# A change to a kernel

A Trainium2 kernel in raw Bass. Each change is traced through the code before it is run; then its result is given, and at the end why.

## The inputs

From the reference program:

~~~python
D_MODEL = 1024
BATCH = 1
SEQ = 256
DEPTH = 2
HEAD_DIM = 64
SB_HEADS = (3 * D_MODEL) // (8 * HEAD_DIM)
FOX_HEADS = (3 * D_MODEL) // (8 * HEAD_DIM)
SB_DIM = SB_HEADS * HEAD_DIM
FOX_DIM = FOX_HEADS * HEAD_DIM
POOL_WINDOWS = (2, 4, 8, 16)
POOL_DIM = D_MODEL // 4
POOL_GROUP = POOL_DIM // len(POOL_WINDOWS)
MIX_DIM = SB_DIM + FOX_DIM + POOL_DIM
SPLIT_POINTS = [SB_DIM, 2 * SB_DIM, 3 * SB_DIM,
                3 * SB_DIM + FOX_DIM, 3 * SB_DIM + 2 * FOX_DIM, 3 * SB_DIM + 3 * FOX_DIM,
                3 * SB_DIM + 3 * FOX_DIM + FOX_HEADS]
C_IN = 3 * SB_DIM + 3 * FOX_DIM + FOX_HEADS + POOL_DIM
Q_BLOCK = 128
MEM_LEN = 256
XA_HEADS = 4
XA_HEAD_DIM = D_MODEL // XA_HEADS
D_FF = ((8 * D_MODEL // 3 + 255) // 256) * 256
N_EXPERTS = 8
TOP_K = 2
MOE_BLOCK = 256
N_DENSE = (DEPTH + 1) // 2
N_MOE = DEPTH // 2
EPS = 1e-6
kernel_name = 'hymba_sb_fox_pool_moe_trunk'
_drawn_inputs = setup_inputs
def setup_inputs(seed: int = 0) -> dict:
    key = jax.random.key(seed)
    ks = jax.random.split(key, 26)
    f32 = jnp.float32
    def nrm(k, shape, fan_in):
        return jax.random.normal(k, shape, f32) * (fan_in ** -0.5)
    def gain(k, shape):
        return 1.0 + 0.05 * jax.random.normal(k, shape, f32)
    return {
        'x': jax.random.normal(ks[0], (BATCH, SEQ, D_MODEL), f32),
        'mem': jax.random.normal(ks[1], (BATCH, MEM_LEN, D_MODEL), f32),
        'mix_norm_pre': gain(ks[2], (DEPTH, D_MODEL)),
        'mix_norm_post': gain(ks[3], (DEPTH, D_MODEL)),
        'w_in': nrm(ks[4], (DEPTH, D_MODEL, C_IN), D_MODEL),
        'b_forget': 2.0 + 0.5 * jax.random.normal(ks[5], (DEPTH, FOX_HEADS), f32),
        'pool_w': nrm(ks[6], (DEPTH, len(POOL_WINDOWS), POOL_GROUP, POOL_GROUP), POOL_GROUP),
        'pool_scale': 1.0 + 0.1 * jax.random.normal(ks[7], (DEPTH, POOL_DIM), f32),
        'w_out': nrm(ks[8], (DEPTH, MIX_DIM, D_MODEL), MIX_DIM),
        'xa_norm_pre': gain(ks[9], (DEPTH, D_MODEL)),
        'xa_norm_post': gain(ks[10], (DEPTH, D_MODEL)),
        'mem_norm': gain(ks[11], (DEPTH, D_MODEL)),
        'xa_wq': nrm(ks[12], (DEPTH, D_MODEL, D_MODEL), D_MODEL),
        'xa_wkv': nrm(ks[13], (DEPTH, D_MODEL, 2 * D_MODEL), D_MODEL),
        'xa_wo': nrm(ks[14], (DEPTH, D_MODEL, D_MODEL), D_MODEL),
        'ffn_norm_pre': gain(ks[15], (DEPTH, D_MODEL)),
        'ffn_norm_post': gain(ks[16], (DEPTH, D_MODEL)),
        'dense_w_gate': nrm(ks[17], (N_DENSE, D_MODEL, D_FF), D_MODEL),
        'dense_w_up': nrm(ks[18], (N_DENSE, D_MODEL, D_FF), D_MODEL),
        'dense_w_down': nrm(ks[19], (N_DENSE, D_FF, D_MODEL), D_FF),
        'router_w': nrm(ks[20], (N_MOE, D_MODEL, N_EXPERTS), D_MODEL),
        'moe_w_gate': nrm(ks[21], (N_MOE, N_EXPERTS, D_MODEL, D_FF), D_MODEL),
        'moe_w_up': nrm(ks[22], (N_MOE, N_EXPERTS, D_MODEL, D_FF), D_MODEL),
        'moe_w_down': nrm(ks[23], (N_MOE, N_EXPERTS, D_FF, D_MODEL), D_FF),
    }
def setup_inputs(seed=0):
    import zlib
    import numpy as np
    out = dict(_drawn_inputs(seed))
    spreads = {}
    factors = {}
    for name, (base, spread) in spreads.items():
        noise = np.random.default_rng([zlib.crc32(name.encode()), seed]).standard_normal(out[name].shape)
        drawn = base * np.exp(spread * noise) if base else spread * noise
        out[name] = __import__('jax').numpy.asarray(drawn.astype(out[name].dtype))
    for name, factor in factors.items():
        out[name] = (out[name] * factor).astype(out[name].dtype)
    return out
~~~

## The kernel

This version passes the check below. Parts that the changes do not touch are left out, as marked.

~~~python
from contextlib import ExitStack, nullcontext
import numpy as np
import concourse.bass as bass
from concourse import mybir
ALU = mybir.AluOpType
ACT = mybir.ActivationFunctionType
AX_X = mybir.AxisListType.X
F32 = mybir.dt.float32
F32R = mybir.dt.float32r
I32 = mybir.dt.int32
U32 = mybir.dt.uint32
P = 128
D = 1024
SEQ = 256
DEPTH = 2
KT = D // P
TT = SEQ // P
HD = 64
HEADS = 6
# ... lines 20 to 27 left out
EXPERTS = 8
# ... lines 29 to 32 left out
BANKS = 8
LOW = -1.0e30
TRI = P + SEQ
# ... lines 36 to 42 left out
HALF_BLOCK = P // 2
# ... lines 44 to 67 left out
C_IDENT, C_TRI, C_NEG, C_ONES = 0, 128, 256, 384
C_STRICT, C_MIN, C_CAUSAL = 640, 1024, 1408
C_IOTA, C_INV, C_EPS, C_TWICE, C_FOLD, C_END = 1792, 2048, 2560, 2561, 2689, 2817
# ... lines 71 to 92 left out
def build(nc, a, out, consts_dram):
    with ExitStack() as ctx:
        def sb(name, shape, dt=F32):
            return ctx.enter_context(nc.sbuf_tensor(name, shape, dt))
        def sem(name):
            return ctx.enter_context(nc.semaphore(name))
        banks = ctx.enter_context(nc.psum_tensor("banks", [P, BANKS, HALF], F32))
# ... lines 100 to 103 left out
        rows = sb("rows", [P, 2, 2 * KT * SEQ], F32R)
        res = sb("res", [P, TT, D])
# ... lines 106 to 111 left out
        count_i = sb("count_i", [P, EXPERTS], I32)
        topi = sb("topi", [P, TT, 8], U32)
        poolw = sb("poolw", [P, DEPTH, 2, P])
        w_forget = sb("w_forget", [P, DEPTH, KT, HEADS])
        with ExitStack() as before_experts:
            xn = before_experts.enter_context(nc.sbuf_tensor("xn", [P, TT, D], F32))
            phase = before_experts.enter_context(nc.sbuf_tensor("phase", [P, 9 * D], F32))
        xn_low = sb("xn_low", [P, TT, D], F32R)
        xn_high = sb("xn_high", [P, TT, D], F32R)
# ... lines 121 to 126 left out
        ones = cst[:, C_ONES:C_ONES + SEQ]
        strict = cst[:, C_STRICT:C_STRICT + TRI]
        low_min = cst[:, C_MIN:C_MIN + TRI]
        causal = cst[:, C_CAUSAL:C_CAUSAL + TRI]
        iota = cst[:, C_IOTA:C_IOTA + SEQ]
# ... lines 132 to 143 left out
        def plain(t):
            return t.bitcast(F32)
# ... lines 146 to 168 left out
        gpre = after_heads[:, 0:D]
# ... lines 170 to 190 left out
        logits = view(small, 32, TT, 8)
        top = view(small, 48, TT, 8)
        topf = view(small, 64, TT, 8)
        first = view(small, 80, TT, 8)
        second = view(small, 96, TT, 8)
        chosen = view(small, 112, TT, 8)
        gate = view(small, 144, TT, 8)
        rank = view(small, 160, TT, 8)
        gap = view(small, 192, TT)
        egap = view(small, 194, TT)
        gate1 = view(small, 196, TT)
        gate2 = view(small, 198, TT)
# ... lines 203 to 205 left out
        up_to_half = view(small, 304, 8)
        past_half = view(small, 312, 8)
# ... lines 208 to 219 left out
        dve_step = sem("dve_step")
        pool_step = sem("pool_step")
        tile_full = sem("tile_full")
# ... lines 223 to 246 left out
        gpre_in, router_ready = sem("gpre_in"), sem("router_ready")
        row_gained, row_high, row_low = sem("row_gained"), sem("row_high"), sem("row_low")
# ... lines 249 to 252 left out
        gap_ready, gap_exp = sem("gap_ready"), sem("gap_exp")
        chosen_ready = sem("chosen_ready")
        rank_full, rank_ready = sem("rank_full"), sem("rank_ready")
        place_ready, place_g_ready = sem("place_ready"), sem("place_g_ready")
        gathered, x_ready = sem("gathered"), sem("x_ready")
        spread_full, spread_ready = sem("spread_full"), sem("spread_ready")
        sum_full, sum_added = sem("sum_full"), sem("sum_added")
# ... lines 260 to 262 left out
        def after(layer, stage):
            return tile(layer, stage, COUNT[stage] - 1) + 1
# ... lines 265 to 276 left out
        def wait_used(eng, layer, c, r):
# ... lines 278 to 283 left out
            if p < PIECES:
                stage, i = PIECE_TILES[p]
                eng.wait_ge(tile_full, tile(layer, stage, i + 1) + 1)
# ... lines 287 to 292 left out
        def split_tile(layer, stage, i):
# ... lines 294 to 298 left out
            for j in range(2):
                d = 2 * i + j
                g = GAIN_OF[stage] + KT * layer + d
                high, low = (mix_high, mix_low) if stage == "xaT" else (x_high, x_low)
# ... lines 303 to 347 left out
        def tokens_of(eng, e):
            return eng.value_load(count_i[0:1, e:e + 1], min_val=0, max_val=SEQ)
        def experts(eng, name, do):
            for e in range(EXPERTS):
                tokens = tokens_of(eng, e)
                eng.br_cond(tokens < HALF_BLOCK + 1, f"{name}_one{e}", f"{name}_more{e}")
                with nc.body(f"{name}_one{e}", valid_engines=[eng.engine]):
                    ahead = do(e, 1)
# ... lines 356 to 375 left out
        def _(sp):
# ... lines 377 to 396 left out
            def columns(c, src):
# ... lines 398 to 469 left out
        def _(pool):
            steps = [0]
            def chain(ins):
                steps[0] += 1
                ins.then_inc(pool_step, 1)
                pool.wait_ge(pool_step, steps[0])
# ... lines 476 to 488 left out
            for layer in range(DEPTH):
                wait_moved(pool, after(layer, "mixT"))
                chain(pool.memset(flat_xn[:, 0:(HEADS + 1) * SEQ], 0.0))
                for h in range(HEADS):
                    chain(pool.tensor_scalar(decay_q[32:32 + HEADS, h, :], ones[32:32 + HEADS, :],
                                             ident[32:32 + HEADS, 32 + h:33 + h], None, ALU.mult))
                pool.memset(decay_k[0:HEADS, :], 1.0).then_inc(decay_set, 1)
                pool.wait_ge(decay_set, layer + 1)
                chain(pool.memset(u_pad[:, :, 0:PAD], 0.0))
                wait_moved(pool, after(layer, "u"))
                for c in range(2):
                    u = u_pad[:, c, :]
                    end = PAD + SEQ
                    def wider(dst, src, shift):
                        lo = 2 * shift - 1
                        chain(pool.tensor_tensor(dst[:, lo:end], src[:, lo:end], src[:, lo - shift:end - shift], ALU.add))
# ... lines 505 to 509 left out
                    for half, src in enumerate((run_a, run_b)):
                        rows = slice(64 * half, 64 * half + 64)
                        chain(pool.tensor_tensor(pool_r[rows, c, :], src[rows, PAD:end], inv_count[rows, c, :], ALU.mult))
                        ins = pool.tensor_tensor(pool_r[rows, c, :], pool_r[rows, c, :], u[rows, PAD:end], ALU.subtract)
                        chain(ins)
                pool.engine_nop().then_inc(pool_ready, 1)
# ... lines 516 to 529 stand in the diff
                    g = gate[:, t, e:e + 1]
                    wide = place_g[:, t, :].rearrange("p (b h s) -> p b h s", b=2, h=2)
                    slots = iota.rearrange("p (b h s) -> p b h s", b=2, h=2)
                    pool.tensor_scalar(wide[:, :, 0, :], slots[:, :, 0, :], rank[:, t, e:e + 1], g, ALU.is_equal, ALU.mult)
                    for b in range(2):
                        ins = pool.tensor_scalar(wide[:, b, 1, :], slots[:, b, 1, :], rank_twice[:, b, t, e:e + 1], g,
                                                 ALU.is_equal, ALU.mult)
                    ins.then_inc(place_g_ready, 1)
            def places(e):
                pool.wait_ge(gathered, KT * e)
                for t in range(TT):
                    pool.tensor_scalar(place[:, t, :], iota, rank[:, t, e:e + 1], chosen[:, t, e:e + 1],
                                       ALU.is_equal, ALU.mult).then_inc(place_ready, 1)
            pool.wait_ge(rank_ready, 2)
            for e in range(EXPERTS):
                gated_places(e)
                if e + 1 < EXPERTS:
                    places(e + 1)
        @block.scalar
        def _(act):
            steps = [0]
            def chain(ins):
                steps[0] += 1
                ins.then_inc(act_step, 1)
                act.wait_ge(act_step, steps[0])
            def move(out_, in_, scale=1.0):
                return act.activation(out_, in_, ACT.Copy, scale=scale)
            def split(layer, c, r=0):
                wait_used(act, layer, c, r)
                act.wait_ge(raw_in[c % RAW], (r + c // RAW + 1) * (16 * PIECE_DMAS))
                move(w_high[:, c % SPLIT, :], raw[:, c % RAW, :]).then_inc(high_ready, 1)
            def rms(n, src, arrived):
                for t in range(TT):
                    arrived(t)
                    act.activation(xn[:, t, :], src[:, t, :], ACT.Square,
# ... lines 565 to 568 left out
                pair = slice(2 * n, 2 * n + 2)
                chain(act.activation(stats[:, 1, pair], stats[:, 0, pair], ACT.Ln, bias=eps, scale=1.0 / D))
                act.activation(stats[:, 2, pair], stats[:, 1, pair], ACT.Exp, scale=-0.5).then_inc(rms_ready, 1)
# ... lines 572 to 577 left out
                rms(norm(layer, 2 * q), h_res, arrived)
            def post(layer, q):
                def arrived(t):
                    if q < 2:
                        wait_moved(act, after(layer, ("out", "xo")[q]))
                    elif layer == 0:
# ... lines 584 to 590 stand in the diff
                if splits(layer, stage):
                    act.wait_ge(tile_full, n + 1)
                    for dst, src, gain, _ in split_tile(layer, stage, i):
                        ins = move(dst, src, gain)
                    ins.then_inc(tile_high, 1)
                elif MOVER[n] == 0:
                    act.wait_ge(tile_full, n + 1)
                    plain_tile(move, layer, stage, i).then_inc(tile_act, 1)
            def memory(layer):
                rms(norm(layer, 0) + 1, mem_n, lambda t: act.wait_ge(mem_in, 16 * (layer + 1)))
            def take_all(layer, stage, start=0, stop=BANKS, last_split=True):
# ... lines 602 to 612 left out
            def heads(layer):
                for i in range(HEADS + 2):
# ... lines 615 to 626 left out
                    if 1 <= i <= HEADS:
                        j, n = i - 1, HEADS * layer + i - 1
                        act.wait_ge(sb_logw, n + 1)
                        act.activation(sb_w[:, j % 2, :], sb_w[:, j % 2, :], ACT.Exp).then_inc(sb_wt, 1)
                        act.wait_ge(fox_turned, n + 1)
                        move(fox_pT[:, j % 2, :], banks[:, 5, 0:TRI]).then_inc(fox_pt, 1)
                    if i >= 2 and i % 2 == 1:
                        pair = (i - 3) // 2
                        act.wait_ge(sb_out, HEADS * layer + 2 * pair + 2)
                        move(mix_high[:, pair, :], banks[:, 7, 0:SEQ]).then_inc(sb_high, 1)
                        act.wait_ge(fox_out, HEADS * layer + 2 * pair + 2)
                        move(mix_high[:, PAIRS + pair, :], banks[:, 6, 0:SEQ]).then_inc(fox_high, 1)
            def xa_heads(layer):
                for i in range(XH + 2):
# ... lines 641 to 650 left out
                    if 1 <= i <= XH:
                        j, n = i - 1, XH * layer + i - 1
                        act.wait_ge(xa_turned, n + 1)
                        move(x_pT[:, j % 2, :], banks[:, 2 + j % 2, :]).then_inc(xa_pt, 1)
# ... lines 655 to 659 left out
            def turned(n, blocks):
                act.wait_ge(hidden_turned, n + 1)
                move(hT_high[:, :, 0:blocks * P], turned_bank[:, :, 0:blocks * P]).then_inc(hT_half, 1)
# ... lines 663 to 675 left out
            def take_output(layer, c, r, y, blocks):
                act.wait_ge(mixed, r * RAW + (c + 1 - before_mixer(layer)))
                move(*halves_of_output(y, blocks)[0]).then_inc(y_act, 1)
# ... lines 679 to 687 left out
            def take_gathered(e, tokens, columns, at):
                def some(groups):
                    for d in columns:
                        act.wait_ge(gathered, KT * e + d + 1)
                        dst = rows[:, e % 2, d * 2 * SEQ:(d + 1) * 2 * SEQ].rearrange("p (s h) -> p h s", h=2)
                        src = banks[:, at(d), :].rearrange("p (h s) -> p h s", h=2)
                        some_slots = slice(0, groups * HALF_BLOCK)
                        move(dst[:, :, some_slots], src[:, :, some_slots]).then_inc(x_ready, 1)
                with act.If(tokens < HALF_BLOCK + 1):
                    some(1)
                with act.Else():
                    some(GROUPS)
            def ahead(c):
                c += SPLIT
                if c < c_moe + MIXER * EXPERTS:
                    wait_mixed(act, c - SPLIT)
                    act.wait_ge(raw_in[c % RAW], (c // RAW + 1) * (16 * PIECE_DMAS))
                    move(w_high[:, c % SPLIT, :], raw[:, c % RAW, :]).then_inc(high_ready, 1)
            def expert(e, groups):
# ... lines 707 to 713 left out
                def take_silu(s):
                    if stacked:
                        act.wait_ge(gate_whole, WIDE_STEPS * e + s + 1)
                    else:
                        wait_mixed(act, piece(e, "gate", s, of_step(s) - 1))
# ... lines 719 to 721 left out
                def take_turned(s):
                    act.wait_ge(hidden_turned, step_at(e, s) + 1)
                    src = turned_of(s, blocks)
                    move(eT_high[:, 0:2 * of_step(s), 0:blocks * P], src).then_inc(hT_half, 1)
# ... lines 726 to 768 left out
                move(*halves_of_output(y_sb, blocks)[0]).then_inc(y_act, 1)
# ... lines 770 to 772 left out
            for layer in range(DEPTH):
# ... lines 774 to 776 left out
                if layer == 0:
                    act.wait_ge(tile_full, 1)
                    move(gcols[:, :], banks[:, 0, 0:G_ROWS]).then_inc(tile_act, 1)
# ... lines 780 to 786 left out
                wait_moved(act, after(layer, "f"))
# ... lines 788 to 807 left out
                take_all(layer, "xo", last_split=False)
                post(layer, 1)
                split_behind(layer, "xo")
                pre(layer, 2)
                take_all(layer, "ffT")
                c = first_piece(layer) + PIECES
# ... lines 814 to 826 stand in the diff
            for t in range(TT):
                act.wait_ge(h_ready, TT * (3 * DEPTH - 1) + t + 1)
                act.dma_start(out[0, t * P:(t + 1) * P, :], h_res[:, t, :]).then_inc(out_done, 16)
            act.wait_ge(out_done, TT * 16)
        @block.vector
        def _(dve):
            steps = [0]
            def chain(ins):
                steps[0] += 1
                ins.then_inc(dve_step, 1)
                dve.wait_ge(dve_step, steps[0])
            def inv_rms(n, t):
                return stats[:, 2, 2 * n + t:2 * n + t + 1]
            def pre(layer, q):
                n = norm(layer, 2 * q)
                dve.wait_ge(rms_ready, n + 1)
                for t in range(TT):
                    dve.tensor_scalar(xn[:, t, :], h_res[:, t, :], inv_rms(n, t), None, ALU.mult).then_inc(xn_ready, 1)
            def post(layer, q):
                n, p = norm(layer, 2 * q + 1), 3 * layer + q
                dve.wait_ge(gpost_in, 16 * (p + 1))
                for t in range(TT):
                    dve.wait_ge(squared, TT * n + t + 1)
                    dve.tensor_tensor(res[:, t, :], res[:, t, :], gpost, ALU.mult).then_inc(gained, 1)
                dve.wait_ge(gained, TT * (p + 1))
                dve.wait_ge(rms_ready, n + 1)
                for t in range(TT):
                    dve.scalar_tensor_tensor(out=h_res[:, t, :], in0=res[:, t, :], scalar=inv_rms(n, t),
                                             in1=h_res[:, t, :], op0=ALU.mult, op1=ALU.add).then_inc(h_ready, 1)
            def move(out_, in_, scale=1.0):
                return dve.tensor_scalar(out_, in_, scale, None, ALU.mult)
            def low(out_, in_, high, gain=None):
                if gain is None:
                    return dve.tensor_tensor(out_, in_, plain(high), ALU.subtract)
                return dve.scalar_tensor_tensor(out=out_, in0=in_, scalar=gain, in1=plain(high), op0=ALU.mult,
                                                op1=ALU.subtract)
            def split(layer, c, r=0):
                dve.wait_ge(high_ready, r * RAW + (c + 1))
                low(w_low[:, c % SPLIT, :], raw[:, c % RAW, :], w_high[:, c % SPLIT, :]).then_inc(low_ready, 1)
            def take(layer, stage, i):
# ... lines 867 to 872 left out
                elif MOVER[n] == 1:
                    dve.wait_ge(tile_full, n + 1)
                    plain_tile(move, layer, stage, i).then_inc(tile_dve, 1)
            def memory(layer):
                n = norm(layer, 0) + 1
                dve.wait_ge(rms_ready, n + 1)
                for t in range(TT):
                    dve.tensor_scalar(mem_n[:, t, :], mem_n[:, t, :], inv_rms(n, t), None, ALU.mult).then_inc(mem_ready, 1)
# ... lines 881 to 892 left out
            def decay(layer):
                fl, fa, fc = (forget[0:HEADS, r, :] for r in range(3))
                wait_moved(dve, after(layer, "f"))
# ... lines 896 to 903 left out
                dve.tensor_scalar(decay_k[32:32 + HEADS, :], fc, -1.0, None, ALU.mult).then_inc(decay_ready, 1)
            def heads(layer):
                for i in range(HEADS + 2):
                    if i < HEADS:
# ... lines 908 to 915 left out
                        dve.tensor_scalar(fox_nmax[:, i % 2, :], fox_max[:, i % 2, :], -1.0, None,
                                          ALU.mult).then_inc(fox_masked, 1)
# ... lines 918 to 920 left out
                        dve.tensor_tensor(sb_keep[:, i % 2, :], sb_keep[:, i % 2, :], strict, ALU.mult).then_inc(sb_kept, 1)
# ... lines 922 to 933 left out
                    if i >= 2 and i % 2 == 1:
                        pair = (i - 3) // 2
                        dve.wait_ge(sb_high, PAIRS * layer + pair + 1)
                        low(mix_low[:, pair, :], banks[:, 7, 0:SEQ], mix_high[:, pair, :]).then_inc(sb_mix, 1)
                        dve.wait_ge(fox_high, PAIRS * layer + pair + 1)
                        low(mix_low[:, PAIRS + pair, :], banks[:, 6, 0:SEQ], mix_high[:, PAIRS + pair, :]).then_inc(fox_mix, 1)
            def xa_heads(layer):
                for i in range(XH + 2):
                    if i < XH:
# ... lines 943 to 946 left out
                        dve.tensor_scalar(x_nmax[:, i % 2, :], x_max[:, i % 2, :], -1.0, None, ALU.mult).then_inc(xa_max, 1)
# ... lines 948 to 960 left out
            def product(c, r, n, blocks):
# ... lines 962 to 964 left out
                dve.tensor_tensor(hidden.rearrange("p b f -> p (b f)")[:, cols],
                                  silu_g.rearrange("p b f -> p (b f)")[:, cols],
                                  banks[:, 5, cols], ALU.mult).then_inc(hidden_ready, 1)
            def turned(n, blocks):
                dve.wait_ge(hT_half, n + 1)
                low(*(t[:, :, 0:blocks * P] for t in (hT_low, turned_bank, hT_high))).then_inc(hT_ready, 1)
# ... lines 971 to 979 left out
            def take_output(layer, c, r, y, blocks):
                dve.wait_ge(mixed, r * RAW + (c + 1 - before_mixer(layer)))
                move(*halves_of_output(y, blocks)[1]).then_inc(y_dve, 1)
            def find_places(e):
                for t in range(TT):
                    dve.tensor_scalar(place[:, t, :], iota, rank[:, t, e:e + 1], chosen[:, t, e:e + 1],
                                      ALU.is_equal, ALU.mult).then_inc(place_ready, 1)
# ... lines 987 to 994 left out
            def ahead(c):
                c += SPLIT
                if c < c_moe + MIXER * EXPERTS:
                    dve.wait_ge(high_ready, c + 1)
                    low(w_low[:, c % SPLIT, :], raw[:, c % RAW, :], w_high[:, c % SPLIT, :]).then_inc(low_ready, 1)
            def add_share(e, i):
# ... lines 1001 to 1007 stand in the diff
                    dve.wait_ge(silu_ready, step_at(e, s) + 1)
                    if stacked:
                        dve.wait_ge(up_whole, WIDE_STEPS * e + s + 1)
                    else:
                        wait_mixed(dve, piece(e, "up", s, of_step(s) - 1))
                    both, at = inner[:, 0:blocks, 0:width(s)], bank_of(1, s, 0, blocks)
                    dve.tensor_tensor(both, both, banks[:, at:at + blocks, 0:width(s)], ALU.mult).then_inc(hidden_ready, 1)
                def take_turned(s):
                    dve.wait_ge(hT_half, step_at(e, s) + 1)
                    src, parts = turned_of(s, blocks), slice(0, 2 * of_step(s))
                    for b in range(blocks):
                        if stacked and b == blocks - 1:
                            second = slice(b * P + HALF_BLOCK, (b + 1) * P)
                            high = eT_high[:, parts, second]
                            ins = low(high, src[:, :, second], high)
                        else:
                            cols = slice(b * P, (b + 1) * P)
                            ins = low(eT_low[:, parts, cols], src[:, :, cols], eT_high[:, parts, cols])
                    ins.then_inc(hT_ready, 1)
                for s in range(WIDE_STEPS):
# ... lines 1028 to 1030 left out
                    if two:
                        ahead(piece(e, "gate", s, 0))
                    if blocks == 1 and s:
                        take_turned(s - 1)
                    ahead(piece(e, "gate", s, of_step(s) - 1))
# ... lines 1036 to 1038 left out
                    if two:
                        ahead(piece(e, "up", s, 0))
                    ahead(piece(e, "up", s, of_step(s) - 1))
# ... lines 1042 to 1045 left out
                    if s:
                        for i in range(2):
                            ahead(piece(e, "down", s - 1, i))
                hint = dve.mark_branch_hint_location() if groups == 1 else None
                take_turned(WIDE_STEPS - 1)
                wait_mixed(dve, piece(e, "down", WIDE_STEPS - 1))
# ... lines 1052 to 1085 stand in the diff
                    for b, shifted in enumerate((up_to_half, past_half)):
# ... lines 1087 to 1092 stand in the diff
                if layer:
                    split(layer - 1, first_piece(layer) - 1 + SPLIT)
                if layer == 0:
                    dve.wait_ge(tile_act, 1)
                take_all(layer, "mixT")
                if layer == 0:
# ... lines 1099 to 1104 left out
                if layer == 0:
                    for k in range(KT):
                        g = G_FF + KT * (DEPTH - 1) + k
                        ins = dve.tensor_scalar(router[:, k, :], router[:, k, :], gcols[:, g:g + 1], None, ALU.mult)
# ... lines 1109 to 1122 left out
                take_all(layer, "xo", last_split=False)
                post(layer, 1)
                pre(layer, 2)
                split_behind(layer, "xo")
                take_all(layer, "ffT")
                c = first_piece(layer) + PIECES
# ... lines 1129 to 1137 stand in the diff
                post(layer, 2)
        @block.tensor
        def _(pe):
            def bank(n):
                if n >= BANKS:
                    m = n - BANKS
                    pe.wait_ge((tile_act, tile_dve)[MOVER[m]], MOVER[:m + 1].count(MOVER[m]))
                return banks[:, n % BANKS, :]
# ... lines 1146 to 1148 left out
            def product(dst, stay, move, start, stop, stacked=False):
                if stacked:
                    pe.matmul(dst, stay[0], move[0], start=start, stop=False, skip_group_check=True)
                    return pe.matmul(dst, stay[0], move[1], start=False, stop=stop, skip_group_check=True)
                pe.matmul(dst, stay[0], move[0], start=start, stop=False, skip_group_check=True)
                pe.matmul(dst, stay[0], move[1], start=False, stop=False, skip_group_check=True)
                return pe.matmul(dst, stay[1], move[0], start=False, stop=stop, skip_group_check=True)
# ... lines 1156 to 1160 left out
            def turn_stage(layer, stage, src, ready, count):
                pe.wait_ge(ready, count)
                for i in range(COUNT[stage]):
# ... lines 1164 to 1168 left out
                    ins.then_inc(tile_full, 1)
            def pieces(layer, stage, tokens=None, x=x_parts):
                for i in range(COUNT[stage]):
# ... lines 1172 to 1183 left out
                    for k in range(KT):
                        if tokens is None:
                            stay, move = parts(wt, every, k, cols), parts(x, every, k, every)
                        else:
                            stay, move = parts(tokens, every, k, cols), parts(wt, every, k, every)
                        ins = product(dst, stay, move, k == 0, k == KT - 1)
                    ins.then_inc(tile_full, 1)
            def heads(layer):
                wait_moved(pe, after(layer, "v"))
                pe.wait_ge(decay_ready, layer + 1)
                for i in range(HEADS + 2):
                    if i < HEADS:
                        rows, c, n = slice(HD * (i % 2), HD * (i % 2) + HD), i // 2, HEADS * layer + i
# ... lines 1197 to 1200 left out
                        for t, cols, keys in ((0, slice(0, P), P), (1, slice(P, TRI), SEQ)):
                            pe.matmul(b[:, cols], fq[:, t * P:(t + 1) * P], fk[:, 0:keys], start=(t == 0), stop=False,
                                      skip_group_check=True)
# ... lines 1204 to 1209 left out
                        pe.matmul(b[:, SEQ:TRI], sk[:, P:SEQ], sq[:, P:SEQ], start=False, stop=False,
                                  skip_group_check=True).then_inc(sb_scored, 1)
                    if 1 <= i <= HEADS:
# ... lines 1213 to 1218 left out
                        pe.matmul(b[:, SEQ:TRI], neg_tri, keep[:, SEQ:TRI], start=False, stop=True,
                                  skip_group_check=True).then_inc(sb_summed, 1)
# ... lines 1221 to 1226 left out
                    if i >= 2:
                        j, n = i - 2, HEADS * layer + i - 2
                        out_rows, pairs = slice(HD * (j % 2), HD * (j % 2) + HD), PAIRS * layer + j // 2
                        for kind, b, wt, ready, moved, done in ((0, 7, sb_w, sb_wt, sb_mix, sb_out),
# ... lines 1231 to 1237 left out
                            pe.matmul(o[:, P:SEQ], v1, wt[:, j % 2, SEQ:TRI], start=False, stop=True,
                                      skip_group_check=True).then_inc(done, 1)
                pe.wait_ge(sb_mix, PAIRS * (layer + 1))
                pe.wait_ge(fox_mix, PAIRS * (layer + 1))
            def xa_heads(layer):
                wait_moved(pe, after(layer, "xq"))
                for i in range(XH + 2):
                    if i < XH:
# ... lines 1246 to 1248 left out
                        for t in range(TT):
                            for k in range(2):
                                ins = pe.matmul(banks[:, i % 2, t * SEQ:(t + 1) * SEQ], xqT[:, 2 * i + k, t * P:(t + 1) * P],
                                                xkT[:, 2 * i + k, :], start=(t == 0 and k == 0), stop=(k == 1),
                                                skip_group_check=True)
# ... lines 1254 to 1280 left out
            def gate_or_up(c, at, half, x=x_parts, turned=None):
                wait_parts(c)
                wt = weights(at, KT, FFC)
                for b in range(TT):
                    for k in range(KT):
                        if turned is not None and b == 0:
                            wait_turned(turned, "ffT", k)
# ... lines 1288 to 1315 left out
            def gather(e, columns, at):
                pe.wait_ge(place_ready, TT * (e + 1))
                for d in columns:
# ... lines 1319 to 1322 left out
                    ins.then_inc(gathered, 1)
            def share(e, halves):
# ... lines 1325 to 1327 left out
                def add(blocks):
# ... lines 1329 to 1338 left out
            def expert(e, groups):
# ... lines 1340 to 1347 left out
                def columns(kind, half, s):
# ... lines 1349 to 1359 left out
                def whole(half, s):
# ... lines 1361 to 1364 left out
                    pe.matmul(banks[:, bank_of(half, s, blocks - 1, blocks), 0:width(s)], fold, low_rows[:, half, 0:width(s)],
                              start=False, stop=True, skip_group_check=True).then_inc(done, 1)
                def turn(s):
                    pe.wait_ge(hidden_ready, step_at(e, s) + 1)
                    dst = turned_of(s, blocks)
                    for b in range(blocks):
                        for j in range(2 * of_step(s)):
                            ins = pe.matmul(dst[:, j, b * P:(b + 1) * P], inner[:, b, j * P:(j + 1) * P],
                                            twice if stacked(b) else ident, start=True, stop=True)
                    ins.then_inc(hidden_turned, 1)
# ... lines 1375 to 1382 stand in the diff
                        wt = weights(c % SPLIT, FPS, D)
                        for b in of:
                            cols = slice(b * P, (b + 1) * P)
                            for hh in range(2):
                                for j in range(FPS):
                                    ins = product(banks[:, 2 * b + hh, :],
                                                  (eT_high[:, 2 * i + j, cols], eT_low[:, 2 * i + j, cols]),
                                                  parts(wt, every, j, slice(hh * HALF, (hh + 1) * HALF)),
# ... lines 1391 to 1400 left out
                def next_rows(pair, at):
                    if e + 1 < EXPERTS:
                        if blocks == 1 and pair[0]:
                            pe.wait_ge(x_ready, KT * (e + 1) + pair[0])
                        gather(e + 1, pair, at)
                pe.wait_ge(x_ready, KT * (e + 1))
                hint = None
                for s in range(WIDE_STEPS):
# ... lines 1409 to 1437 left out
                    if 1 <= s <= 4 and e + 1 < EXPERTS:
                        pe.wait_ge(x_ready, KT * (e + 1) + 2 * s)
# ... lines 1440 to 1449 left out
            pe.transpose(bank(0)[:, 0:G_ROWS], grow[0:G_ROWS, :], ident[0:G_ROWS, 0:G_ROWS]).then_inc(tile_full, 1)
            for layer in range(DEPTH):
# ... lines 1452 to 1460 left out
                ins.then_inc(tile_full, 1)
# ... lines 1462 to 1469 left out
                for c in range(COUNT["pool"]):
                    pe.matmul(bank(tile(layer, "pool", c))[:, 0:SEQ], poolw[:, layer, c, :], pool_r[:, c, :],
                              start=True, stop=True).then_inc(tile_full, 1)
                wait_moved(pe, after(layer, "pool"))
                pieces(layer, "out", mix_parts)
                wait_moved(pe, after(layer, "memT"))
                pieces(layer, "xk")
                pieces(layer, "xv", x_parts)
                wait_moved(pe, after(layer, "xaT"))
# ... lines 1479 to 1481 left out
                turn_stage(layer, "ffT", xn, xn_ready, TT * (3 * layer + 3))
# ... lines 1483 to 1492 left out
                    pe.wait_ge(y_dve, 1)
                    continue
                wait_moved(pe, after(layer, "ffT"))
                pe.wait_ge(router_ready, 1)
                for t in range(TT):
                    for k in range(KT):
# ... lines 1499 to 1511 stand in the diff
                pe.wait_ge(rank_ready, 1)
                gather(0, range(KT), lambda d: d)
                experts(pe, "pe", expert)
                share(EXPERTS - 1, range(4))
_INS = ["x", "mem", "mix_norm_pre", "mix_norm_post", "w_in", "b_forget", "pool_w", "pool_scale", "w_out",
        "xa_norm_pre", "xa_norm_post", "mem_norm", "xa_wq", "xa_wkv", "xa_wo", "ffn_norm_pre", "ffn_norm_post",
# ... lines 1518 to 1534 left out
~~~

## The check

Each version is built for the chip and then run in the instruction-level simulator with its race detector on. The run must end, and the outputs must be finite and agree with the reference within bounds. A version can fail by a data race, a semaphore race, a deadlock, NaN or inf, wrong values, a read of memory that it has not written, or a refusal by the build. The simulator fills memory that was never written with NaN and refuses most reads of bytes that still belong to an earlier tile. The race detector takes semaphore waits and drains, with what follows from them, as order. Queue order serves between TensorE's matmuls and transposes, except in the row-tile case below; on another engine it does not order a compute instruction's write after an earlier compute instruction's read, whatever the distance. It also counts as data races, when nothing orders them, two engines on one PSUM bank and 32-partition quadrant, reads included; two matmuls from different row tiles of one tiling mode into one bank and quadrant; and two Pool instructions in which different Q7 cores both read or both write the same 16 partitions, the cores being counted from each operand's start partition. A wait on an engine's compute instruction covers its earlier compute instructions. Most reads of SBUF or PSUM bytes last written under another tensor's name are refused, padding included.

## Change 1, to the kernel above

~~~diff
--- before.py
+++ after.py
@@ -516,14 +516,6 @@
             last = DEPTH - 1
             pool.wait_ge(xa_mix, XH * DEPTH)
             pool.dma_start(gpre, a["ffn_norm_pre"][last:last + 1, :].to_broadcast([P, D])).then_inc(gpre_in, 16)
-            pool.wait_ge(gpre_in, 16)
-            pool.wait_ge(tile_full, after(last, "ffT"))
-            for t in range(TT):
-                pool.tensor_tensor(xn[:, t, :], xn[:, t, :], gpre, ALU.mult).then_inc(row_gained, 1)
-            for t in range(TT):
-                pool.wait_ge(row_high, t + 1)
-                pool.tensor_tensor(xn_low[:, t, :], xn[:, t, :], plain(xn_high[:, t, :]),
-                                   ALU.subtract).then_inc(row_low, 1)
             def gated_places(e):
                 pool.wait_ge(spread_full, e)
                 for t in range(TT):
@@ -584,7 +576,7 @@
                         act.wait_ge(y_act, 1)
                         act.wait_ge(y_dve, 1)
                     else:
-                        act.wait_ge(sum_added, 1 + 4 * EXPERTS)
+                        act.wait_ge(sum_added, 4 * EXPERTS)
                 rms(norm(layer, 2 * q + 1), res, arrived)
             def take(layer, stage, i):
                 n = tile(layer, stage, i)
@@ -814,13 +806,13 @@
                 if layer == 0:
                     dense(0, c, res)
                 else:
-                    act.wait_ge(gap_ready, 1)
-                    act.activation(egap[:, :], gap[:, :], ACT.Exp).then_inc(gap_exp, 1)
                     for t in range(TT):
                         act.wait_ge(row_gained, t + 1)
                         move(xn_high[:, t, :], xn[:, t, :]).then_inc(row_high, 1)
+                    act.wait_ge(gap_ready, 1)
+                    act.activation(egap[:, :], gap[:, :], ACT.Exp).then_inc(gap_exp, 1)
                     act.wait_ge(rank_ready, 1)
-                    take_gathered(0, tokens_of(act, 0), range(KT), lambda d: d % BANKS)
+                    take_gathered(0, tokens_of(act, 0), (0, 1, 2, 4, 6), lambda d: d)
                     experts(act, "act", expert)
                     act.preload_act_table_set("natural_log_exp_and_others")
                 post(layer, 2)
@@ -1001,7 +993,10 @@
                 t, hh = i // 2, i % 2
                 dve.wait_ge(sum_full, e * 4 + (i + 1))
                 dst = res[:, t, hh * HALF:(hh + 1) * HALF]
-                dve.tensor_tensor(dst, banks[:, i, :], dst, ALU.add).then_inc(sum_added, 1)
+                if e == 0:
+                    move(dst, banks[:, i, :]).then_inc(sum_added, 1)
+                else:
+                    dve.tensor_tensor(dst, banks[:, i, :], dst, ALU.add).then_inc(sum_added, 1)
             def expert(e, groups):
                 blocks, stacked = (groups + 1) // 2, groups % 2
                 def multiply(s):
@@ -1052,34 +1047,49 @@
                 move(*halves_of_output(y_sb, blocks)[1]).then_inc(y_dve, 1)
                 ahead(piece(e, "down", WIDE_STEPS - 1))
                 return hint
+            def route_rows():
+                dve.wait_ge(gpre_in, 16)
+                dve.wait_ge(tile_full, after(DEPTH - 1, "ffT"))
+                for t in range(TT):
+                    dve.tensor_tensor(xn[:, t, :], xn[:, t, :], gpre, ALU.mult).then_inc(row_gained, 1)
+                for t in range(TT):
+                    dve.wait_ge(row_high, t + 1)
+                    low(xn_low[:, t, :], xn[:, t, :], xn_high[:, t, :]).then_inc(row_low, 1)
             def route():
                 dve.wait_ge(logits_full, 1)
                 chain(dve.tensor_copy(logits.rearrange("p a b -> p (a b)"), banks[:, 7, 0:TT * 8]))
                 for t in range(TT):
-                    chain(dve.max(top[:, t, :], logits[:, t, :]))
-                    chain(dve.max_index(topi[:, t, :], top[:, t, :], logits[:, t, :]))
-                    chain(dve.tensor_copy(topf[:, t, :], topi[:, t, :]))
-                    chain(dve.tensor_scalar(first[:, t, :], iota[:, 0:8], topf[:, t, 0:1], None, ALU.is_equal))
-                    chain(dve.tensor_scalar(second[:, t, :], iota[:, 0:8], topf[:, t, 1:2], None, ALU.is_equal))
-                    dve.tensor_tensor(chosen[:, t, :], first[:, t, :], second[:, t, :], ALU.add).then_inc(chosen_ready, 1)
+                    ins = dve.max(top[:, t, :], logits[:, t, :])
+                chain(ins)
+                for t in range(TT):
+                    ins = dve.max_index(topi[:, t, :], top[:, t, :], logits[:, t, :])
+                chain(ins)
+                chain(dve.tensor_copy(topf, topi[:, :, :]))
+                for t in range(TT):
+                    dve.tensor_scalar(first[:, t, :], iota[:, 0:8], topf[:, t, 0:1], None, ALU.is_equal)
+                    ins = dve.tensor_scalar(second[:, t, :], iota[:, 0:8], topf[:, t, 1:2], None, ALU.is_equal)
+                chain(ins)
+                dve.tensor_tensor(chosen, first, second, ALU.add).then_inc(chosen_ready, 1)
                 dve.tensor_tensor(gap[:, :], top[:, :, 1], top[:, :, 0], ALU.subtract).then_inc(gap_ready, 1)
                 dve.wait_ge(gap_exp, 1)
                 chain(dve.tensor_scalar(gate2[:, :], egap[:, :], 1.0, None, ALU.add))
                 chain(dve.reciprocal(gate1[:, :], gate2[:, :]))
                 chain(dve.tensor_tensor(gate2[:, :], egap[:, :], gate1[:, :], ALU.mult))
-                for t in range(TT):
-                    chain(dve.tensor_scalar(gate[:, t, :], first[:, t, :], gate1[:, t:t + 1], None, ALU.mult))
-                    chain(dve.scalar_tensor_tensor(out=gate[:, t, :], in0=second[:, t, :], scalar=gate2[:, t:t + 1],
-                                                   in1=gate[:, t, :], op0=ALU.mult, op1=ALU.add))
                 dve.wait_ge(rank_full, 1)
+                dve.tensor_copy(count_i[:, :], banks[:, 6, TT * 8:TT * 8 + 8]).then_inc(rank_ready, 1)
                 chain(dve.tensor_copy(rank, view(banks[:, 6, :], 0, TT, 8)))
-                counts = banks[:, 6, TT * 8:TT * 8 + 8]
+                find_places(0)
                 counted = logits[:, 0, :]
-                chain(dve.tensor_copy(counted, counts))
-                dve.tensor_copy(count_i[:, :], counted).then_inc(rank_ready, 1)
-                find_places(0)
-                chain(dve.tensor_scalar(up_to_half, counted, HALF_BLOCK + 0.5, None, ALU.is_lt))
-                chain(dve.tensor_scalar(past_half, counted, P + 0.5, None, ALU.is_gt))
+                chain(dve.tensor_copy(counted, banks[:, 6, TT * 8:TT * 8 + 8]))
+                for t in range(TT):
+                    ins = dve.tensor_scalar(gate[:, t, :], first[:, t, :], gate1[:, t:t + 1], None, ALU.mult)
+                chain(ins)
+                for t in range(TT):
+                    ins = dve.scalar_tensor_tensor(out=gate[:, t, :], in0=second[:, t, :], scalar=gate2[:, t:t + 1],
+                                                   in1=gate[:, t, :], op0=ALU.mult, op1=ALU.add)
+                chain(ins)
+                dve.tensor_scalar(up_to_half, counted, HALF_BLOCK + 0.5, None, ALU.is_lt)
+                dve.tensor_scalar(past_half, counted, P + 0.5, None, ALU.is_gt)
                 chain(dve.tensor_scalar(half_more, counted, P + HALF_BLOCK + 0.5, None, ALU.is_lt))
                 chain(dve.tensor_tensor(past_half, past_half, half_more, ALU.mult))
                 for t in range(TT):
@@ -1087,6 +1097,11 @@
                         ins = dve.scalar_tensor_tensor(out=rank_twice[:, b, t, :], in0=shifted, scalar=float(HALF_BLOCK),
                                                        in1=rank[:, t, :], op0=ALU.mult, op1=ALU.add)
                 ins.then_inc(rank_ready, 1)
+            def take_gathered(columns):
+                for d in columns:
+                    dve.wait_ge(gathered, d + 1)
+                    dst = rows[:, 0, d * 2 * SEQ:(d + 1) * 2 * SEQ].rearrange("p (s h) -> p h s", h=2)
+                    move(dst, banks[:, d, :].rearrange("p (h s) -> p h s", h=2)).then_inc(x_ready, 1)
             dve.wait_ge(consts_in, 16)
             for layer in range(DEPTH):
                 pre(layer, 0)
@@ -1129,9 +1144,9 @@
                 if layer == 0:
                     dense(0, c, res)
                 else:
+                    route_rows()
                     route()
-                    dve.memset(res[:, :, :], 0.0).then_inc(sum_added, 1)
-                    dve.wait_ge(sum_added, 1)
+                    take_gathered((3, 5, 7))
                     experts(dve, "dve", expert)
                     for i in range(4):
                         add_share(EXPERTS - 1, i)
@@ -1375,8 +1390,8 @@
                 def outputs(s, of=None):
                     of = range(blocks) if of is None else of
                     pe.wait_ge(hT_ready, step_at(e, s) + 1)
-                    if s == 0:
-                        pe.wait_ge(sum_added, 4 * e + 1)
+                    if e and s == 0:
+                        pe.wait_ge(sum_added, 4 * e)
                     for i in range(of_step(s)):
                         c = piece(e, "down", s, i)
                         wait_parts(c)
@@ -1499,13 +1514,13 @@
                         ins = pe.matmul(banks[:, 7, t * 8:t * 8 + 8], xT[:, k, t * P:(t + 1) * P], router[:, k, :],
                                         start=(k == 0), stop=(k == KT - 1))
                 ins.then_inc(logits_full, 1)
-                pe.wait_ge(chosen_ready, TT)
-                before, all_rows = strict[:, 0:P], ones[:, 0:P]
-                for at, terms in ((0, ((before, 0),)), (8, ((all_rows, 0), (before, 1))),
-                                  (16, ((all_rows, 0), (all_rows, 1)))):
-                    for m, (mask, t) in enumerate(terms):
-                        ins = pe.matmul(banks[:, 6, at:at + 8], mask, chosen[:, t, :],
-                                        start=(m == 0), stop=(m == len(terms) - 1))
+                pe.wait_ge(chosen_ready, 1)
+                ahead, every_row = strict[:, 0:P], ones[:, 0:P]
+                for at, mask, which in ((0, ahead, slice(0, TT)), (8, every_row, slice(0, 1)),
+                                        (16, every_row, slice(0, 1)), (16, every_row, slice(1, TT))):
+                    ins = pe.matmul(banks[:, 6, at:at + 8 * (which.stop - which.start)], mask,
+                                    chosen[:, which, :].rearrange("p t e -> p (t e)"), start=(at == 0),
+                                    stop=(which.stop == TT and at > 0), skip_group_check=True)
                 ins.then_inc(rank_full, 1)
                 pe.wait_ge(row_high, TT)
                 pe.wait_ge(row_low, TT)
~~~

### Trace

1. Hunks, in order.
 - Pool: loses its waits on `gpre_in` and `tile_full`, its two `row_gained` multiplies on `xn`, and its two `row_low` subtractions into `xn_low`. The DMA into `gpre` stays.
 - Scalar `post`: `sum_added` goes from `1 + 4 * EXPERTS` to `4 * EXPERTS`.
 - Scalar main: the `row_high` moves now precede `gap_exp`. Columns 0, 1, 2, 4 and 6 of the first gather are taken here.
 - Vector `add_share`: for `e == 0` it copies bank i into `res` instead of adding.
 - Vector: `route_rows` is new. `route` is reordered over `top`, `topi`, `topf`, `first`, `second`, `chosen`, `gate`, `rank`, `count_i`, `counted` and bank 6. `take_gathered` for columns 3, 5 and 7 is new.
 - Vector main: the `res` memset and its `sum_added` increment are removed.
 - Tensor `outputs`: waits `4 * e`, and only for e above 0.
 - Tensor ranking: `chosen_ready` 1 instead of 2, and four matmuls into bank 6, columns 0 to 24.

2. Rows. Does moving the gain to Vector break an order? Vector waits `gpre_in` 16 and `tile_full` through `ffT`, then multiplies `xn[:, t, :]` by `gpre` and increments `row_gained`. Scalar waits `row_gained` t+1 and writes `xn_high`. Vector waits `row_high` t+1 and runs `low(xn_low[:, t, :], xn[:, t, :], xn_high[:, t, :])`. The read of `xn` follows its write through Scalar's round trip. Closed.

3. Can this new order deadlock? Scalar no longer waits for `gap_ready` first, which matters because `gap` is now made after `route_rows`. Scalar sends `row_high` 1 and 2, Vector finishes the subtractions, then `route` produces `gap_ready`, and Scalar answers with `gap_exp`. Tensor needs `chosen_ready` 1, which Vector gives before it waits for `gap_exp`. No cycle appears.

4. Do the waits removed from Pool leave it unguarded? Its next work is behind `pool.wait_ge(rank_ready, 2)`. The second increment sits on the last `rank_twice` instruction, and Vector had already waited for `gpre_in` and `tile_full`. Pool inherits both, and the wait covers the earlier Vector writes of `gate`, `rank` and `rank_twice`. Closed.

5. Start of `route`. The two `max` instructions write separate rows of `top`; the chain on the last covers both before `max_index`. The same shape covers `topi`, then `topf`, then `first` and `second`. `chosen` is one add over [P, 2, 8], with a single increment that matches the new wait of 1. `gap` reads `top` after a chain. Closed.

6. Ranking matmuls in bank 6. The trips are (0, ahead, 0:2) into columns 0 to 16 with `start=True`; (8, every_row, 0:1) into 8 to 16; (16, every_row, 0:1) into 16 to 24; and (16, every_row, 1:2) into 16 to 24 with `stop=True`. Does the third, with `start=False`, add to stale data? The Trainium skill's PSUM page states that a `first_mm` matmul clears the bits of the whole 2 KiB bank on the quadrants written, and a later matmul overwrites where the bit is clear. Columns 16 to 24 are clear, so trip three overwrites and trip four adds. Columns 8 to 16 hold strict of tile 1 plus all of tile 0. The results equal the old ones.

7. Middle of `route`, by order of issue after `rank_full` 1:
 - `dve.tensor_copy(count_i[:, :], banks[:, 6, TT * 8:TT * 8 + 8]).then_inc(rank_ready, 1)`;
 - the chained copy of `rank` from bank 6, columns 0 to 16;
 - `find_places(0)`, whose two instructions each increment `place_ready`;
 - `chain(dve.tensor_copy(counted, banks[:, 6, TT * 8:TT * 8 + 8]))`.
 The last is a third read of bank 6, columns 16 to 24, issued after `place_ready` can be 2. Before the change all reads of that bank preceded `find_places(0)`, and `counted` was filled before `rank_ready`.

8. What holds Tensor back from bank 6 at that point? After its ranking, Tensor waits `row_high` 2, `row_low` 2 (both met before `route` began) and `rank_ready` 1, which the `count_i` copy gives. Then comes `gather(0, range(KT), lambda d: d)`, which begins `pe.wait_ge(place_ready, TT * (e + 1))`, that is 2. Both increments belong to `find_places(0)`. The gather then fills bank d for d = 0 to 7, and d = 6 writes bank 6, which Scalar later reads whole through `src = banks[:, at(d), :]`.

9. Does anything later stand between the copy into `counted` and the d = 6 matmuls? The copy increments only `dve_step`, on which only Vector's `chain` is printed waiting. `rank_ready` 2 comes after the copy, but Tensor's printed wait is for 1. The eight columns use eight different banks, so no bank is reused and no `x_ready` wait is printed there. The inside of the column loop is left out; the printed waits give no edge from this read. Columns 0 to 5 of the gather come first and take time, but that is timing, not order.

10. Does `place_ready` 2 cover the copy by the rule that a wait covers earlier instructions? The copy is issued after the second `find_places` instruction, so it is a later one and is not covered. Vector's read of bank 6, on all partitions, and Tensor's write of the same bank are unordered, and columns 16 to 24 overlap as well. The PSUM page also names a TensorE write beside a VectorE read in one bank and quadrant as a collision. The finding is a data race.

11. Remaining places. Vector's new `take_gathered` reads banks 3, 5 and 7 after `gathered` 4, 6 and 8, and writes columns of `rows[:, 0, ...]` apart from Scalar's. `x_ready` gets five increments from Scalar and three from Vector, which make the 8 that Tensor awaits before expert 0. Later gathers are issued after that wait, so Scalar's increments for expert 1 cannot fill in early.

12. `count_i` and its users: Scalar and Tensor load it after `rank_ready` 1, and Vector after chains that cover its write. The later `gate` writes are chained before being read. `past_half` and `up_to_half` are covered by the chain on `half_more`.

13. `sum_added`: expert 0 gives 4 increments with a copy into `res`, so no zeroing is needed. Expert 1's `outputs` waits 4, expert 7's waits 28, and `post` waits 32. The total 8 × 4 agrees.

14. Weighing: semaphore counts, bank flags and values hold. The one fault is the late copy of `counted` out of bank 6 against the gather's column 6. It is missing an edge on every schedule, so the detector is expected to report it even when the copy finishes in time. The forecast is a data race on PSUM bank 6.

Verdict before the run: it fails with a data race (chance of passing: 7 in 100).

### Result

The version failed with a data race.

~~~text
PsumBankConflict: PSUM bank conflict (core 0): PE WRITE(banks) and the earlier DVE READ(banks) both use PSUM bank 6, partitions 0-31, and nothing orders them: the earlier instruction is DVE instruction #523 and engine PE is only synchronized with DVE instructions through #522.
Prior Instruction I-9372 : DVE TensorCopy out=[dt.float32@small_set+32:[[328, 128], [1, 8]]] in=[dt.float32@banks_set+3088:[[4096, 128], [1, 8]]]  update:S[dve_step]++1
Current Instruction I-17244 :  PE Matmult out=[dt.float32@banks_set+3072:[[4096, 128], [1, 256]]] in=[dt.float32r@place_set:[[512, 128], [1, 256]], dt.float32r@xn_high_set+768:[[2048, 128], [1, 128]]] start_tensor_calc=True stop_tensor_calc=False tile_size=(128, 128) tile_position=(0, 0) 
~~~

## Trying a fix

Steps 7 to 10 found this: DVE #523 is the `counted` copy reading bank 6, columns 16 to 24; PE's write is the gather's column 6. Its `place_ready` wait covers DVE only through #522, the second `find_places(0)` instruction. The read must precede those increments.

~~~diff
--- before.py
+++ after.py
@@ -1079,7 +1079,7 @@
                 dve.tensor_copy(count_i[:, :], banks[:, 6, TT * 8:TT * 8 + 8]).then_inc(rank_ready, 1)
                 chain(dve.tensor_copy(rank, view(banks[:, 6, :], 0, TT, 8)))
-                find_places(0)
                 counted = logits[:, 0, :]
                 chain(dve.tensor_copy(counted, banks[:, 6, TT * 8:TT * 8 + 8]))
+                find_places(0)
                 for t in range(TT):
                     ins = dve.tensor_scalar(gate[:, t, :], first[:, t, :], gate1[:, t:t + 1], None, ALU.mult)
~~~

All three Vector reads of bank 6 now precede both `place_ready` increments, so the gather's wait for 2 covers them. No count changes, no space is added, and `counted` still overwrites `logits` only after chained readers. The remaining risk is a second fault hidden by the first, perhaps where Vector's `take_gathered` writes `rows` or in the order kept by left-out lines. The printed waits show none, so passing is likely. Chance of passing: 87 in 100.

The patched version passed the check.

The pass confirms that the early `place_ready` release was the only fault the check met; the patched version was not run on a chip. The patch cures it: all three Vector reads of bank 6 in `route` are now issued before `find_places(0)`. It gives up only the overlap of the `counted` copy with the start of the gather, and every other line of the change stays. The read did not have to precede those increments, as the section on the fix says it must: an increment after the read, on which Tensor waits before the column 6 matmuls, would also have ordered the two.

## Why change 1 failed

The deciding rule is the check's: two engines on one PSUM bank and quadrant must be ordered, and a wait on an engine's compute instruction covers its earlier compute instructions, not later ones. In the kernel before the change, both the `rank` and `counted` reads stood ahead of `find_places(0)`.

On a chip the PSUM page makes overlapping accesses raise `PSUM_COLLISION` and return wrong read data, and a late read would return gathered values as counts. Whether they overlap is open (not run): six columns of matmuls come first.

The trace in hindsight. The forecast before the run was right. Step 10 decided it with "it is a later one and is not covered", and steps 7 to 9 supplied the order of issue, the `place_ready` wait that Tensor makes and the lack of a later edge.

Two side remarks are false. Step 8 says `row_high` and `row_low` were "both met before `route` began"; Vector waited for `row_high` 2, but the second `row_low` was only issued by then. Step 8 also says Scalar "later reads whole"; under `tokens < HALF_BLOCK + 1` it moves only slots 0 to 64 of each half.

Step 9 left the inside of the column loop open; the message settles that no edge stands there. The patched version supports steps 2 to 6 and 11 to 13 under this check.

To carry over. When a copy out of a PSUM bank is moved past an instruction whose increment releases another engine to refill that bank, check that every remaining read of the bank is issued before that increment or is ordered before the refill by another wait, because the wait on that increment covers only earlier instructions.
